# A change to a kernel

A Trainium2 kernel in raw Bass. Each change is traced through the code before it is run; then its result is given, and at the end why.

## The inputs

From the reference program:

~~~python
D_MODEL = 1024
BATCH = 1
SEQ = 2048
DEPTH = 1
N_META = 16
RWKV_HEADS = 16
RWKV_HEAD_DIM = 64
RWKV_WIDTH = RWKV_HEADS * RWKV_HEAD_DIM
LORA_W = 64
LORA_A = 64
SB_HEADS = 16
SB_HEAD_DIM = 64
SB_WIDTH = SB_HEADS * SB_HEAD_DIM
SB_BLOCK = 128
N_BRANCH = 2
RWKV_SHIFT_COLS = 3 * RWKV_WIDTH + LORA_W + LORA_A
IN_SIZES = (RWKV_SHIFT_COLS, RWKV_WIDTH, SB_WIDTH, SB_WIDTH, SB_WIDTH, SB_WIDTH, N_BRANCH * D_MODEL)
IN_COLS = RWKV_SHIFT_COLS + RWKV_WIDTH + 4 * SB_WIDTH + N_BRANCH * D_MODEL
RMS_EPS = 1e-6
GN_EPS = 64e-5
L2_EPS = 1e-12
DECAY_SCALE = 0.6065306597126334
kernel_name = "hybrid_rwkv7_stickbreaking_gated_layer"
_drawn_inputs = setup_inputs
def setup_inputs(seed: int = 0) -> dict:
    key = jax.random.key(seed)
    ks = jax.random.split(key, 18)
    f32 = jnp.float32
    def nrm(k, shape, s):
        return jax.random.normal(k, shape, f32) * s
    return {
        "x": nrm(ks[0], (BATCH, SEQ, D_MODEL), 1.0),
        "meta_tokens": nrm(ks[1], (N_META, D_MODEL), 1.0),
        "pre_norm_g": 1.0 + nrm(ks[2], (DEPTH, D_MODEL), 0.05),
        "post_norm_g": 1.0 + nrm(ks[3], (DEPTH, D_MODEL), 0.05),
        "w_in": nrm(ks[4], (DEPTH, D_MODEL, IN_COLS), D_MODEL ** -0.5),
        "rwkv_mu": jax.random.uniform(ks[5], (DEPTH, RWKV_SHIFT_COLS), f32),
        "rwkv_w0": nrm(ks[6], (DEPTH, RWKV_WIDTH), 0.5),
        "rwkv_w_up": nrm(ks[7], (DEPTH, LORA_W, RWKV_WIDTH), 0.5 * LORA_W ** -0.5),
        "rwkv_a0": nrm(ks[8], (DEPTH, RWKV_WIDTH), 0.5),
        "rwkv_a_up": nrm(ks[9], (DEPTH, LORA_A, RWKV_WIDTH), 0.5 * LORA_A ** -0.5),
        "rwkv_k_k": 0.85 + nrm(ks[10], (DEPTH, RWKV_WIDTH), 0.05),
        "rwkv_k_a": 1.0 + nrm(ks[11], (DEPTH, RWKV_WIDTH), 0.05),
        "rwkv_r_k": nrm(ks[12], (DEPTH, RWKV_HEADS, RWKV_HEAD_DIM), 0.1),
        "rwkv_gn_g": 1.0 + nrm(ks[13], (DEPTH, RWKV_WIDTH), 0.05),
        "rwkv_gn_b": nrm(ks[14], (DEPTH, RWKV_WIDTH), 0.02),
        "w_proj_rwkv": nrm(ks[15], (DEPTH, RWKV_WIDTH, D_MODEL), RWKV_WIDTH ** -0.5),
        "w_proj_sb": nrm(ks[16], (DEPTH, SB_WIDTH, D_MODEL), SB_WIDTH ** -0.5),
        "w_out": nrm(ks[17], (DEPTH, D_MODEL, D_MODEL), D_MODEL ** -0.5),
    }
def setup_inputs(seed=0):
    import zlib
    import numpy as np
    out = dict(_drawn_inputs(seed))
    spreads = {}
    factors = {'rwkv_k_k': 7.411, 'rwkv_gn_b': 4.931}
    for name, (base, spread) in spreads.items():
        noise = np.random.default_rng([zlib.crc32(name.encode()), seed]).standard_normal(out[name].shape)
        drawn = base * np.exp(spread * noise) if base else spread * noise
        out[name] = __import__('jax').numpy.asarray(drawn.astype(out[name].dtype))
    for name, factor in factors.items():
        out[name] = (out[name] * factor).astype(out[name].dtype)
    return out
~~~

## The kernel

This version passes the check below. Parts that the changes do not touch are left out, as marked.

~~~python
from collections import namedtuple
from contextlib import ExitStack
import concourse.bass as bass
from concourse import mybir
ALU = mybir.AluOpType
ACT = mybir.ActivationFunctionType
F32 = mybir.dt.float32
F32R = mybir.dt.float32r
P = 128
D = 1024
SEQ = 2048
META = 16
HEADS = 16
DH = 64
PAIRS = HEADS // 2
KC = D // P
CHUNK = 64
# ... lines 18 to 28 left out
        self.name, self.tok0, self.size = name, tok0, size
# ... lines 30 to 42 left out
def project_phase(nc, sem, t, io, scratch, half):
    SG, RG, N, T0 = half.streams, half.real, half.size, half.tok0
    G, C0 = len(SG), half.tok0 // CHUNK
    NCG = N // CHUNK
# ... lines 47 to 63 left out
    with ExitStack() as ctx:
        sb = lambda name, shape, dt=F32: ctx.enter_context(nc.sbuf_tensor(f"{name}{half.name}", shape, dt))
# ... lines 66 to 74 left out
        keep, grow = sb("keep", [P, NCG, CHUNK + 1]), sb("grow", [P, NCG, CHUNK])
# ... lines 76 to 145 left out
        def _(sp):
# ... lines 147 to 151 left out
            def rows(k):
# ... lines 153 to 173 left out
            def load_x(n):
                row, m, at = tiles[n]
# ... lines 176 to 179 left out
                else:
                    sp.dma_start(x[n % 4], io["x"][row:row + P, :]).then_inc(x_in[n % 4], 16)
            def constant(name, src, done):
                dst = stage[0][:, 0:P] if name == "ones_sum" else t[name][:, :]
                sp.dma_start(dst, io[src]).then_inc(done, 16)
# ... lines 185 to 205 left out
            with sp.Fori(0, PAIRS) as k:
                for j in range(BLOCKS):
# ... lines 208 to 214 left out
                    if j == BKS:
                        store_staged(k, BQ, "q_hi", 0)
                        for g, (at, size) in enumerate(RG):
# ... lines 218 to 220 left out
                            sp.dma_start(scratch["q_lo"][rows(k), c:c + size], q_lo[g][:, 0:size].bitcast(F32)).then_inc(ql_sent, 16)
                    if j == BVS:
                        for g, (at, size) in enumerate(SG):
# ... lines 224 to 226 left out
                            sp.dma_start(scratch["k_hi"][rows(k), c], k_hi[:, at:at + size].bitcast(F32)).then_inc(kh_sent, 16)
                            parted_by(sp, k, AT[BKS] + g)
                            sp.sem_inc(sp_go, 1)
                            sp.dma_start(scratch["k_lo"][rows(k), c], k_lo[:, at:at + size].bitcast(F32)).then_inc(kl_sent, 16)
                    if j == BGR:
                        for g, (at, size) in enumerate(SG):
# ... lines 233 to 242 left out
                            dst = scratch["kb"][c:c + n, :, bass.ds(k, 1), :].rearrange("n p o c -> p n (o c)")
                            sp.dma_start(dst[DH:P, :, :], kb[DH:P, cs, :, :].rearrange("p n a c -> p n (a c)")).then_inc(kb_sent, 16)
                            sp.dma_start(dst[0:DH, :, 0:CHUNK], kb[0:DH, cs, 1, :]).then_inc(kb_sent, 16)
                            sp.dma_start(dst[0:DH, :, CHUNK:], kb[0:DH, cs, 0, :]).then_inc(kb_sent, 16)
# ... lines 247 to 264 left out
                    if j == BM1:
# ... lines 266 to 268 left out
                        sp.dma_start(scratch["v_edge"][e0:e0 + PAIRS, rows(k)], edge[:, :]).then_inc(edge_sent, 16)
# ... lines 270 to 292 left out
        def _(pe):
# ... lines 294 to 301 left out
            def logits(k, g, at, size):
                if g:
                    now(pe, sig_done, k, g - 1)
                else:
                    pe.wait_ge(up_in, 16 * k + 16)
                    pe.wait_ge(edge_out, k + 1)
                    past(pe, bonus_done, k, G - 1)
                    past(pe, vt_out, k, G - 1)
                pe.matmul(low_bank[:, 0:size], up[0:DH, :], lora[0:DH, at:at + size], start=True, stop=True)
                pe.matmul(up_bank[:, 0:size], up[DH:P, :], lora[DH:P, at:at + size], start=True, stop=True).then_inc(logits_pe, 1)
# ... lines 312 to 360 left out
            def turn(n):
                row, m, at = tiles[n]
                pe.wait_ge(normed, n + 1)
                for part in range(2):
# ... lines 365 to 367 left out
                    for c in range(4):
                        first = P * (4 * part + c)
# ... lines 370 to 422 left out
        def _(act):
# ... lines 424 to 449 left out
            def sigmoids(k, g, at, size):
# ... lines 451 to 454 left out
                act.activation(rate[:, at:at + size], up_bank[:, 0:size], ACT.Sigmoid, bias=col(A0)).then_inc(sig_done, 1)
            def decays(k, g, at, size):
                now(act, run_done, k, g)
                act.activation(keep[:, chunks(at, size), 1:], by_chunk(run, at, size), ACT.Exp, scale=-DECAY_SCALE)
                act.activation(grow[:, chunks(at, size), :], by_chunk(run, at, size), ACT.Exp, scale=DECAY_SCALE).then_inc(exp_done, 1)
            def squares(k, g, at, size):
                mixes(act, k, BK, g)
                act.activation(unit[:, at:at + size], mix[1][:, at:at + size], ACT.Square, scale=col(K_K)).then_inc(sq_done, 1)
# ... lines 463 to 472 left out
            def to_stage(k, j, g, size, func):
# ... lines 474 to 477 left out
                dst = stage[s][:, 0:size]
                act.activation(dst.bitcast(F32R) if j == BQ else dst, bank[slot(i)][:, 0:size], func).then_inc(staged, 1)
# ... lines 480 to 499 left out
            def square_sums(n):
                row, m, at = tiles[n]
# ... lines 502 to 508 left out
            def tile_high_part(n):
                row, m, at = tiles[n]
# ... lines 511 to 573 left out
        def _(dve):
# ... lines 575 to 580 left out
            def shift(count, x, b, src, at, size, out, scalar):
# ... lines 582 to 586 left out
                dve.scalar_tensor_tensor(out[:, at + z:at + size], dif[:, z:size], scalar, src[:, z:size], ALU.mult, ALU.add).then_inc(mixed, 1)
# ... lines 588 to 590 left out
            def running(k, g, at, size):
                now(dve, sig_done, k, g)
                w = run[:, at:at + size]
                dve.tensor_tensor_scan(w, t["restart"][:, 0:size], w, 0.0, ALU.mult, ALU.add).then_inc(run_done, 1)
            def receptance(k, g, at, size):
# ... lines 596 to 598 left out
                dve.tensor_tensor(ar[:, chunks(at, size), 1, :], by_chunk(mix[0], at, size),
                                  keep[:, chunks(at, size), 1:], ALU.mult).then_inc(r_done, 1)
# ... lines 601 to 604 left out
            def bonus_terms(k, g, at, size):
                now(dve, kfin_done, k, g)
                sent_all(dve, bg_sent, k, len(RG))
                dve.scalar_tensor_tensor(bonus[:, at:at + size], mix[0][:, at:at + size], col(R_K),
                                         gain[:, at:at + size], ALU.mult, ALU.mult).then_inc(rk_done, 1)
            def unit_keys(k, g, at, size):
# ... lines 611 to 613 left out
                dve.scalar_tensor_tensor(unit[:, at:at + size], mix[1][:, at:at + size], col(K_K),
                                         unit[:, at:at + size], ALU.mult, ALU.mult).then_inc(kk_done, 1)
            def operands(k, g, at, size):
                cs = chunks(at, size)
                now(dve, kk_done, k, g)
                dve.tensor_tensor(ar[:, cs, 0, :], by_chunk(unit, at, size), keep[:, cs, 0:CHUNK], ALU.mult).then_inc(a_done, 1)
# ... lines 620 to 623 left out
                dve.scalar_tensor_tensor(kb[:, cs, 1, :], by_chunk(rate, at, size), -1.0, grow[:, cs, :],
                                         ALU.mult, ALU.mult).then_inc(b_done, 1)
            def bonuses(k, g, at, size):
                now(dve, bonus_pe, k, g)
                mixes(dve, k, BV, g)
                dve.tensor_tensor(bonus[:, at:at + size], low_bank[:, 0:size], mix[2][:, at:at + size],
                                  ALU.mult).then_inc(bonus_done, 1)
# ... lines 631 to 644 left out
            def gates(k, g, at, size):
# ... lines 646 to 648 left out
                gate = stage[store_of(i)][:, 0:size]
                dve.scalar_tensor_tensor(bonus[:, at:at + size], bonus[:, at:at + size], col(GN_B), gate,
                                         ALU.add, ALU.mult).then_inc(bg_done, 1)
                dve.tensor_scalar(gate, gate, col(GN_G), None, ALU.mult).then_inc(gg_done, 1)
            def normalise(n):
                row, m, at = tiles[n]
# ... lines 655 to 657 left out
                dve.tensor_scalar(hn[n % 3][0:m, :], x[n % 4][0:m, :], rinv[0:m, n:n + 1], None, ALU.mult).then_inc(normed, 1)
            def apply_gain(n):
                row, m, at = tiles[n]
# ... lines 661 to 664 left out
                for part in range(2):
                    ks = slice(4 * part, 4 * part + 4)
                    dve.wait_ge(turned, 2 * n + part + 1)
                    dve.tensor_tensor(gained[n % 3][:, ks, 0:m], turn_bank[(2 * n + part) % 3][:, :, 0:m],
                                      t["pre_g"][:, ks].unsqueeze(2).broadcast_to([P, 4, m]), ALU.mult).then_inc(gained_done, 1)
# ... lines 670 to 680 left out
            dve.memset(keep[:, :, 0:1], 1.0).then_inc(preset, 1)
# ... lines 682 to 696 left out
            if opening:
                dve.wait_ge(par_in, 16)
                by_pair = t["par"][:, 0:MU_LORA].rearrange("p (k c) -> p k c", c=N_COLS)
                dve.tensor_scalar(by_pair[:, :, OMKA], by_pair[:, :, K_A], -1.0, 1.0, ALU.mult, ALU.add).then_inc(adjusted, 1)
# ... lines 701 to 734 left out
        def _(pool):
            def final_keys(k, g, at, size):
# ... lines 737 to 740 left out
                pool.tensor_scalar(gain[:, at:at + size], rate[:, at:at + size], col(K_A),
                                   col(OMKA), ALU.mult, ALU.add).then_inc(gain_done, 1)
                now(pool, gain_done, k, g)
                mixes(pool, k, BK, g)
                pool.tensor_tensor(gain[:, at:at + size], gain[:, at:at + size], mix[1][:, at:at + size],
                                   ALU.mult).then_inc(kfin_done, 1)
# ... lines 747 to 749 left out
                pool.tensor_tensor(kb[:, chunks(at, size), 0, :], by_chunk(gain, at, size), grow[:, chunks(at, size), :],
                                   ALU.mult).then_inc(k_done, 1)
            def scaled_units(k, g, at, size):
                now(pool, kk_done, k, g)
                pool.tensor_tensor(rate[:, at:at + size], rate[:, at:at + size], unit[:, at:at + size],
                                   ALU.mult).then_inc(kka_done, 1)
# ... lines 756 to 766 left out
            with pool.Fori(0, PAIRS) as k:
                for g, (at, size) in enumerate(SG):
                    final_keys(k, g, at, size)
                for g, (at, size) in enumerate(SG):
                    scaled_units(k, g, at, size)
                for g, (at, size) in enumerate(SG):
                    value_steps(k, g, at, size)
QT = SEQ // P
GROUP = 4
GROUPS = QT // GROUP
def keys_of(qt):
    return META + P * (qt + 1)
def pieces_of(qt):
    out, end = [], keys_of(qt)
    while end:
        size = min(512, end)
        out.append((end - size, size))
        end -= size
    return out
GROUPS_ALL = HEADS * GROUPS
LEAD = 2
def rank(g):
    turn = g % (2 * GROUPS)
    return min(turn, 2 * GROUPS - 1 - turn)
def merged(slow, fast):
    out, a, b = [], 0, 0
    reach = max(1, len(slow) - LEAD)
    while a < len(slow) or b < len(fast):
        if b >= len(fast) or (a < len(slow) and (a + 1) * len(fast) <= b * reach):
            out.append(slow[a])
            a += 1
        else:
            out.append(fast[b])
            b += 1
    return out
def attention_schedule():
    logits, values = [], []
# ... lines 804 to 813 stand in the diff
            rows.append(("values", g, kt, nv))
            nv += 1
        values.append(rows)
    order = list(logits[0])
    for g in range(GROUPS_ALL):
        turn = g % (2 * GROUPS)
        following = logits[g + 1] if g + 1 < GROUPS_ALL else []
        if 0 < turn < 2 * GROUPS - 1 and rank(g) == 1 and rank(g + 1) == 0 and g + 2 < GROUPS_ALL:
            following = following + logits[g + 2]
        elif rank(g) == 0 and g + 2 < GROUPS_ALL and g:
            after = logits[g + 2 if turn else g + 1]
            middle = len(after) // 2
            following = after[:middle] if turn else after[middle:]
        order += merged(values[g], following)
    return order
def finishing(order, last_values, lag):
    out, steps, due = [], 0, []
    for e in order:
        out.append(e)
        if e[0] == "values":
            steps += 1
            while due and steps >= due[0][1]:
                out.append(("sum", due.pop(0)[0]))
            if e[3] == last_values[e[1]]:
                due.append((e[1], steps + lag + 1))
    return out + [("sum", g) for g, _ in due]
def attention_phase(nc, sem, t, io, scratch):
# ... lines 841 to 847 stand in the diff
        ps = lambda name, shape: ctx.enter_context(nc.psum_tensor(name, shape, F32))
        q_parts = [sb(f"q_parts{b}", [P, SEQ], F32R) for b in range(2)]
        k_high = [sb(f"k_high{b}", [P, META + SEQ], F32R) for b in range(2)]
        k_low = [sb(f"k_low{b}", [P, META + SEQ], F32R) for b in range(2)]
        dv = [sb(f"dv{b}", [P, 1 + QT, DH]) for b in range(2)]
        dv_diag = [sb(f"dv_diag{b}", [P, QT, DH]) for b in range(2)]
        longest = sum(keys_of(qt) for qt in range(QT - GROUP, QT))
        shortest = sum(keys_of(qt) for qt in range(GROUP))
        kept = [sb(f"kept{b}", [P, shortest if b >= 2 else longest]) for b in range(4)]
# ... lines 857 to 863 stand in the diff
        z = [ps(f"z{b}", [P, 512]) for b in range(ZB)]
        turned = [ps(f"turned{b}", [P, 512]) for b in range(TB)]
        acc = [ps(f"acc{b}", [P, 512]) for b in range(2)]
        const_in, cleared = sem("a_const_in"), sem("a_cleared")
        qk_first, v_first = [[sem(f"a_{x}_first{b}") for b in range(len(FIRST_PARTS))] for x in ("qk", "v")]
        qk_in, v_in = [sem(f"a_qk_in{b}") for b in range(2)], [sem(f"a_v_in{b}") for b in range(2)]
# ... lines 870 to 875 stand in the diff
        def reach(eng, s, count):
            if count > 0:
                eng.wait_ge(s, count)
        def head_of(g):
            return g // GROUPS
        def kept_in(g):
            turn = g % (2 * GROUPS)
            if rank(g) == 0:
                return 2 if turn == 0 else 3
            return (turn - 1) % 2
        def kept_earlier(g):
# ... lines 887 to 892 stand in the diff
            return max(0, kt - GROUP * rank(g))
        @block.sync
        def _(sp):
            def load(head, first, last, qk_sem, v_sem):
                u = head % 2
                rows = slice(DH * head, DH * head + DH)
                low, high = slice(0, DH), slice(DH, P)
                qs = slice(P * first, P * last)
                k0 = P * first + (META if first else 0)
                ks, src = slice(k0, P * last + META), slice(PAD + k0, PAD + P * last + META)
                sp.dma_start(q_parts[u][low, qs].bitcast(F32), scratch["q_hi"][rows, qs]).then_inc(qk_sem, 16)
                sp.dma_start(q_parts[u][high, qs].bitcast(F32), scratch["q_lo"][rows, qs]).then_inc(qk_sem, 16)
                for part in (low, high):
                    sp.dma_start(k_high[u][part, ks].bitcast(F32), scratch["k_hi"][rows, src]).then_inc(qk_sem, 16)
                    sp.dma_start(k_low[u][part, ks].bitcast(F32), scratch["k_lo"][rows, src]).then_inc(qk_sem, 16)
                tiles = slice(first, last)
                by_tile = scratch["dv"][CHUNK:TOK, rows].rearrange("(k p) c -> p k c", p=P)
                edge = scratch["v_edge"][:, rows].rearrange("(o k) c -> o k c", o=1)
                if first == 0:
                    sp.wait_ge(cleared, 2)
                    sp.dma_start(dv[u][0:META, 0, :], scratch["dv"][PAD:CHUNK, rows]).then_inc(v_sem, 16)
# ... lines 914 to 919 stand in the diff
            def store_y(g):
# ... lines 921 to 931 stand in the diff
                    load_gate(g + 2)
                if g % (2 * GROUPS) == 0:
                    head = head_of(g) + 1
                    load(head, 0, QT, qk_in[head % 2], v_in[head % 2])
                if g % (2 * GROUPS) == GROUPS - 1 and head_of(g) + 2 < HEADS:
                    head = head_of(g) + 2
                    load(head, 0, QT, qk_in[head % 2], v_in[head % 2])
            for b in range(2):
                sp.wait_ge(y_sent[b], 16 * (GROUPS_ALL // 2))
        @block.tensor
        def _(pe):
            def loads_of(head):
                return (head + 1) // 2 if head % 2 else head // 2
            def queries_and_keys(g):
                head = head_of(g)
                if head == 0:
                    pe.wait_ge(qk_first[min(rank(g), len(FIRST_PARTS) - 1)], 96)
                else:
                    pe.wait_ge(qk_in[head % 2], 96 * loads_of(head))
            def value_steps(g):
                head = head_of(g)
                if head == 0:
# ... lines 954 to 968 stand in the diff
                reach(pe, copied, num - TB + 1)
                at, size = key_tile(kt)
                for r in range(seen_by(g, kt), GROUP):
                    qt = GROUP * rank(g) + r
                    src = place(g, qt) + at
                    mm = pe.transpose(turned[num % TB][0:size, P * r:P * r + P], kept[kept_in(g)][:, src:src + size],
                                      t["identity"][:, :])
                mm.then_inc(turn_done, 1)
            def products(g, kt, num):
                u, half = head_of(g) % 2, DH * ((kt + 1) % 2)
                own = kt - GROUP * rank(g) >= 0
                last = kt >= GROUP * (rank(g) + 1) - 2
                c0 = P * seen_by(g, kt)
                c1 = c0 + P if own else c0
                out, part = acc[g % 2][half:half + DH, :], w[num % WB]
                if c1 < 512:
                    yield out[:, c1:512], dv[u][:, kt + 1, :], part[:, c1:512], kt <= 0, last and not own, not own
                if own:
                    yield out[:, c0:c1], dv_diag[u][:, kt, :], part[:, c0:c1], False, last, True
            def values(pair):
                g, kt, num = pair[-1]
                pe.wait_ge(copied, num + 1)
                if pair[0][1] < 0:
                    value_steps(g)
                    reach(pe, total_done, g - 1)
                left = [list(products(*one)) for one in pair]
                for step in range(2):
                    for mine in left:
                        if step < len(mine):
                            out, lhs, rhs, start, stop, final = mine[step]
                            mm = pe.matmul(out, lhs, rhs, start=start, stop=stop, skip_group_check=True)
                            if final:
                                mm.then_inc(value_done, 1)
            late = []
            def flush(lag):
                while late:
                    g, kt, _ = late[0]
                    size = 1 if kt == GROUP * (rank(g) + 1) - 1 else 2
                    if len(late) < size + lag:
                        break
                    values([late.pop(0) for _ in range(size)])
            for e in order:
                if e[0] == "logits":
                    logits(*e[1:])
                else:
                    turn(*e[1:])
                    late.append(e[1:])
                    flush(LAG)
            flush(0)
        @block.scalar
# ... lines 1019 to 1029 stand in the diff
                    c0 = P * seen_by(g, kt)
                    act.wait_ge(turn_done, num + 1)
                    if num == 0:
                        act.wait_ge(cleared, 2 + WB)
                    reach(act, value_done, num - WB + 1)
                    act.copy(w[num % WB][0:size, c0:512], turned[num % TB][0:size, c0:512]).then_inc(copied, 1)
                else:
                    g = e[1]
                    act.wait_ge(value_done, last_values[g] + 1)
                    reach(act, total_done, g)
# ... lines 1040 to 1074 stand in the diff
                pool.memset(tile[:, 0, :], 0.0).then_inc(cleared, 1)
            for tile in w:
                pool.memset(tile[:, :], 0.0).then_inc(cleared, 1)
LEVELS = [1, 4, 8, 16, 32]
LAST = len(LEVELS)
HP = PAIRS // 2
Programs = namedtuple("Programs", "sync tensor scalar vector gpsimd")
def rwkv_programs(nc, sem, t, io, scratch, tail):
    with ExitStack() as ctx:
        sb = lambda name, shape, dt=F32: ctx.enter_context(nc.sbuf_tensor(name, shape, dt))
        C = CHUNK
        grid = [P, PAIRS, C]
        tri, eye = sb("tri", [P, len(LEVELS), C]), sb("eye2", [P, C])
        full = [sb(f"full{h}", [P, P]) for h in range(2)]
        AR = [sb(f"AR{b}", [P, PAIRS, 2, C]) for b in range(3)]
        KB = [sb(f"KB{b}", [P, PAIRS, 2, C]) for b in range(3)]
        VU = [sb(f"VU{b}", [P, PAIRS, 2, DH]) for b in range(3)]
        KBt = [sb(f"KBt{b}", [P, PAIRS, 2, DH]) for b in range(3)]
# ... lines 1093 to 1096 left out
        TT = [sb(f"TT{b}", grid) for b in range(3)]
# ... lines 1098 to 1101 left out
        sq_high, sq_low = [sb(f"sq_{part}", grid, F32R) for part in ("high", "low")]
# ... lines 1103 to 1107 left out
        names = """const_in zeroed kbt_pe kbt_out st_pe nt_out st_out off_done tt_init t0_out x_pe x_out t_pe t_out tt_out
            r_pe r_out u_pe u_even u_odd s_pe s_sum s_done lv_pe lv_out ys_pe y_pe yc_out sq_out sq_high sq_low var_pe std_done rstd_done
            y_n1 y_n2 y_done"""
        s = {name: sem("r_" + name) for name in names.split()}
        ar_in, kb_in, v_in = [[sem(f"r_{x}_in{b}") for b in range(3)] for x in ("ar", "kb", "v")]
        gate_in, y_sent = [[sem(f"r_{x}{b}") for b in range(3)] for x in ("gate_in", "y_sent")]
        w_first_in, w_next_in = sem("r_w_first_in"), sem("r_w_next_in")
        y_first_in, y_next_in = sem("r_y_first_in"), sem("r_y_next_in")
        first_high, first_low, y_first_high, y_first_low = [sem("r_" + x) for x in (
            "first_high", "first_low", "y_first_high", "y_first_low")]
        def reach(eng, name, count):
            if count > 0:
                eng.wait_ge(s[name], count)
# ... lines 1121 to 1123 left out
        def inside(n, back, first=0):
# ... lines 1125 to 1133 left out
        def sync(sp):
# ... lines 1135 to 1154 left out
            def store(m, b):
                reach(sp, "y_done", m)
                sp.dma_start(scratch["y"][0:D, bass.ds(C * m - C, C)].rearrange("(k p) c -> p k c", p=P),
                             y_out[b][:, :, :]).then_inc(y_sent[b], 16)
# ... lines 1159 to 1185 left out
            for b in range(3):
                sp.sem_inc(y_sent[b], 16)
# ... lines 1188 to 1332 left out
        def scalar(act):
# ... lines 1334 to 1338 left out
            def body(n, b, turn):
# ... lines 1340 to 1349 left out
                for lv in range(1, LAST + 1):
                    if inside(n, 0):
                        for half in range(2):
                            reach(act, "t_pe", 10 * n + 2 * (lv - 1) + half + 1)
                            dst = T2[:, half, 0, :, :] if lv < LAST else TT[b][:, HP * half:HP * half + HP, :]
                            act.copy(dst, p_bank(half)[:, lv // LAST, :, :]).then_inc(s["t_out"], 1)
# ... lines 1356 to 1381 left out
        def vector(dve):
            def body(n, b, turn):
                b1, b2 = (b + 2) % 3, (b + 1) % 3
                def masked(h, src):
                    reach(dve, "nt_out", 2 * n + h + 1)
                    dve.tensor_tensor(scores[h][b][:, :, :], src[:, :, :],
                                      full[h][:, :].unsqueeze(1).broadcast_to([P, PAIRS, P]), ALU.mult).then_inc(s["st_out"], 1)
# ... lines 1389 to 1392 left out
                if inside(n, 1):
                    reach(dve, "r_pe", n)
                    reach(dve, "lv_out", n)
                    dve.tensor_tensor(R[:, :, :], chain[:, :, :], LV[:, :, :], ALU.add).then_inc(s["r_out"], 1)
# ... lines 1397 to 1405 left out
                for lv in range(1, LAST + 1):
                    if inside(n, 0):
                        for half in range(2):
                            reach(dve, "x_pe", 10 * n + 2 * (lv - 1) + half + 1)
                            dve.tensor_tensor(X[:, half, :, :], x_bank(half), eye[:, :].unsqueeze(1).broadcast_to([P, HP, C]),
                                              ALU.add).then_inc(s["x_out"], 1)
                    if lv == 1 and inside(n, 1) and n < NCH:
                        reach(dve, "s_pe", n)
                        reach(dve, "s_done", n - 1)
                        dve.tensor_tensor(S_sum[:, :, :], chain[:, :, :], S[b1][:, :, :], ALU.add).then_inc(s["s_sum"], 1)
# ... lines 1416 to 1432 left out
        def gpsimd(pool):
            def tt(out, a, b, op, name):
                pool.tensor_tensor(out, a, b, op).then_inc(s[name], 1)
            def body(n, b, turn):
# ... lines 1437 to 1439 left out
                if inside(n, 0):
                    reach(pool, "nt_out", 2 * n + 2)
                    for lv in range(1, LAST + 1):
# ... lines 1443 to 1446 left out
                        if lv == 1:
                            reach(pool, "t_pe", 10 * n)
                            reach(pool, "off_done", LAST * n + 1)
                            pool.tensor_tensor(T2[:, :, 1, :, :], off[0][:, :, :].rearrange("p (a k) c -> p a k c", a=2),
                                               eye[:, :].unsqueeze(1).unsqueeze(1).broadcast_to([P, 2, HP, C]),
                                               ALU.add).then_inc(s["tt_init"], 1)
# ... lines 1453 to 1457 left out
                if inside(n, 4, 1):
# ... lines 1459 to 1462 left out
                    pool.wait_ge(y_sent[c], 16 * (m // 3 + (1 if c else 0)))
# ... lines 1464 to 1475 left out
        def settled(eng):
# ... lines 1477 to 1480 left out
            for b in range(3):
                eng.wait_ge(y_sent[b], 16 + 16 * sum(1 for m in range(1, NCH) if m % 3 == b))
# ... lines 1483 to 1491 left out
GT = 512
Y_SLOTS, M_SLOTS, G_SLOTS = 3, 4, KC
GROUPS_T = SEQ // GT
AHEAD = 3
S_STAGES = GROUPS_T
STAGES = 2 * GROUPS_T
def weight_rows(io, wi):
    part, k = divmod(wi, KC)
    src, row = ((io["w_proj"], D), (io["w_proj"], 0), (io["w_out"], 0))[part]
    return src[row + P * k:row + P * k + P, :]
def y_tile(scratch, i):
    stage, k = divmod(i, KC)
    row = (D if stage < S_STAGES else 0) + P * k
    at = GT * (stage % S_STAGES)
# ... lines 1506 to 1520 left out
def tail_programs(nc, sem, t, io, out, scratch, tail, w_rest, mixed, chunks):
# ... lines 1522 to 1524 left out
    m_in = [sem(f"o_m_in{b}") for b in range(2)]
    m_high, m_low, product_o = sem("o_m_high"), sem("o_m_low"), sem("o_product")
    with ExitStack() as ctx:
        sb = lambda name, shape, dt=F32: ctx.enter_context(nc.sbuf_tensor(name, shape, dt))
# ... lines 1529 to 1532 left out
        gate = [sb(f"merge{b}", [P, GT]) for b in range(G_SLOTS)]
        other = [sb(f"other{b}", [P, GT]) for b in range(M_SLOTS)]
        bank = [ctx.enter_context(nc.psum_tensor(f"bb{b}", [P, GT], F32)) for b in range(KC)]
        w_in = [sem(f"b_w_in{b}") for b in range(2)]
        y_in = [sem(f"b_y_in{b}") for b in range(Y_SLOTS)]
        gate_in = [sem(f"b_gate_in{b}") for b in range(G_SLOTS)]
        other_in = [sem(f"b_other_in{b}") for b in range(M_SLOTS)]
        w_high, w_low, y_high, y_low = sem("b_w_high"), sem("b_w_low"), sem("b_y_high"), sem("b_y_low")
        chunk_used, product = sem("b_chunk_used"), sem("b_product")
        gated, added, sent = sem("b_gated"), sem("b_added"), [sem(f"b_sent{b}") for b in range(G_SLOTS)]
# ... lines 1543 to 1553 left out
        def parts(wi):
            part, k = divmod(wi, KC)
# ... lines 1556 to 1590 left out
        def branch_sync(sp):
# ... lines 1592 to 1597 left out
            def load_gate(stage, m):
                row = (D if stage < S_STAGES else 0) + P * m
# ... lines 1600 to 1602 left out
                sp.dma_start(gate[m][:, :], scratch["merge"][row:row + P, at:at + GT]).then_inc(gate_in[m], 16)
# ... lines 1604 to 1632 left out
        def branch_scalar(act):
            def store(stage, m):
# ... lines 1635 to 1639 left out
                act.dma_start(scratch["mixed"][P * m:P * m + P, at:at + GT], gate[m][:, :]).then_inc(sent[m], 16)
# ... lines 1641 to 1721 left out
    with ExitStack() as ctx:
        sb = lambda name, shape, dt=F32: ctx.enter_context(nc.sbuf_tensor(name, shape, dt))
# ... lines 1724 to 1731 left out
        acc = [ctx.enter_context(nc.psum_tensor(f"oo{b}", [P, D], F32)) for b in range(2)]
# ... lines 1733 to 1772 left out
        def output_tensor(pe):
            for n in range(TILES):
# ... lines 1775 to 1778 left out
                for half in range(2):
# ... lines 1780 to 1782 left out
                    for k in range(KC):
                        dst = acc[u][:, cols]
# ... lines 1785 to 1814 left out
def program(nc, io, out):
    with ExitStack() as ctx:
        taken = []
        def sem(name):
            taken.append(nc.alloc_semaphore(name))
            return taken[-1]
# ... lines 1821 to 1825 left out
        scratch = {
            "ar": dram("ar", (NCH, P, PAIRS, 2 * CHUNK)),
            "kb": dram("kb", (NCH, P, PAIRS, 2 * CHUNK)),
            "v_tok": dram("v_tok", (TOK, D)),
            "bg": dram("bg", (NCH - 1, P, PAIRS, CHUNK)),
            "gg": dram("gg", (NCH - 1, P, PAIRS, CHUNK)),
# ... lines 1832 to 1842 left out
        sb = lambda name, shape, dt=F32: ctx.enter_context(nc.sbuf_tensor(name, shape, dt))
        t = {"identity": sb("t_identity", [P, P]), "pre_g": sb("t_pre_g", [P, KC]), "eps": sb("t_eps", [P, 3]),
             "ones_sum": sb("t_ones_sum", [P, P], F32R), "w_end": sb("t_w_end", [P, NCH, PAIRS])}
        with ExitStack() as held:
            keep = lambda name, shape, dt=F32: held.enter_context(nc.sbuf_tensor(name, shape, dt))
# ... lines 1848 to 1859 left out
        with nc.Block() as block:
            @block.sync
            def _(sp):
# ... lines 1863 to 1866 left out
            def _(pe):
# ... lines 1868 to 1871 left out
            def _(act):
# ... lines 1873 to 1876 left out
            def _(dve):
# ... lines 1878 to 1881 left out
            def _(pool):
# ... lines 1883 to 1885 left out
def kernel(x, meta_tokens, pre_norm_g, post_norm_g, w_in, rwkv_mu, rwkv_w0, rwkv_w_up, rwkv_a0, rwkv_a_up,
# ... lines 1887 to 1909 left out
    before, upto = j < i, j <= i
# ... lines 1911 to 1930 left out
    for name, a in {**given, **constants}.items():
        arrays["in_" + name] = np.ascontiguousarray(a)
        io[name] = nc.dram_tensor("in_" + name, a.shape, mybir.dt.from_np(a.dtype), kind="ExternalInput").ap()
# ... lines 1934 to 1937 left out
~~~

## The check

Each version is built for the chip and then run in the instruction-level simulator with its race detector on. The run must end, and the outputs must be finite and agree with the reference within bounds. A version can fail by a data race, a semaphore race, a deadlock, NaN or inf, wrong values, a read of memory that it has not written, or a refusal by the build. The simulator fills memory that was never written with NaN and refuses most reads of bytes that still belong to an earlier tile.

## Change 1, to the kernel above

~~~diff
--- before.py
+++ after.py
@@ -804,10 +804,12 @@
     nl = nv = 0
     for g in range(GROUPS_ALL):
         rows = []
-        for qt in range(GROUP * rank(g), GROUP * (rank(g) + 1)):
-            for k0, size in pieces_of(qt):
-                rows.append(("logits", g, qt, k0, size, nl))
-                nl += 1
+        for qt in range(GROUP * rank(g), GROUP * (rank(g) + 1), 2):
+            mine, next_tile = pieces_of(qt), pieces_of(qt + 1)
+            for i in range(len(next_tile)):
+                pieces = [(x, *some[i]) for x, some in ((qt, mine), (qt + 1, next_tile)) if i < len(some)]
+                rows.append(("logits", g, [(*piece, nl + j) for j, piece in enumerate(pieces)]))
+                nl += len(pieces)
         logits.append(rows)
         rows = []
         for kt in range(-1, GROUP * (rank(g) + 1)):
@@ -841,7 +843,7 @@
     order = attention_schedule()
     LAG, ZB, TB, KB, WB = 3, 2, 4, 4, 8
     FIRST_PARTS = [(0, GROUP), (GROUP, 2 * GROUP), (2 * GROUP, QT)]
-    last_logits = {e[1]: e[5] for e in order if e[0] == "logits"}
+    last_logits = {e[1]: e[2][-1][3] for e in order if e[0] == "logits"}
     last_values = {e[1]: e[3] for e in order if e[0] == "values"}
     with ExitStack() as ctx:
         sb = lambda name, shape, dt=F32: ctx.enter_context(nc.sbuf_tensor(name, shape, dt))
@@ -857,7 +859,7 @@
         keep = [sb(f"keep{b}", [P, 512]) for b in range(KB)]
         w = [sb(f"w{b}", [P, 512]) for b in range(WB)]
         low_half = sb("low_half", [DH, 512])
-        total = sb("total", [DH, 512])
+        q_again = [sb(f"q_again{b}", [P, 512], F32R) for b in range(2)]
         gate = [sb(f"gate{b}", [DH, 512]) for b in range(2)]
         y = [sb(f"y_sb{b}", [DH, 512]) for b in range(2)]
         hidden = sb("hidden", [P, 512])
@@ -870,6 +872,7 @@
         logits_done, keep_done, scanned = sem("a_logits"), sem("a_keep"), sem("a_scanned")
         turn_done, copied, value_done = sem("a_turned"), sem("a_copied"), sem("a_values")
         half_done, total_done, y_done = sem("a_half"), sem("a_total"), sem("a_y")
+        again_in = [sem(f"a_again_in{b}") for b in range(2)]
         gate_in = [sem(f"a_gate_in{b}") for b in range(2)]
         y_sent = [sem(f"a_y_sent{b}") for b in range(2)]
         block = ctx.enter_context(nc.Block())
@@ -887,6 +890,12 @@
             return next((e for e in range(g - 1, -1, -1) if kept_in(e) == kept_in(g)), None)
         def place(g, qt):
             return sum(keys_of(x) for x in range(GROUP * rank(g), qt))
+        scan_earlier, latest = {}, {}
+        for e in order:
+            if e[0] == "logits":
+                for qt, _, _, num in e[2]:
+                    scan_earlier[num] = latest.get((e[1], qt))
+                    latest[e[1], qt] = num
         def key_tile(kt):
             return (0, META) if kt < 0 else (META + P * kt, P)
         def seen_by(g, kt):
@@ -914,6 +923,9 @@
                 sp.dma_start(dv[u][:, first + 1:last + 1, :], by_tile[:, tiles, :]).then_inc(v_sem, 16)
                 sp.dma_start(dv_diag[u][0:P - 1, tiles, :], by_tile[0:P - 1, tiles, :]).then_inc(v_sem, 16)
                 sp.dma_start(dv_diag[u][P - 1:P, tiles, :], edge[:, tiles, :]).then_inc(v_sem, 16)
+            def load_again(g):
+                row, at = DH * head_of(g), 512 * rank(g)
+                sp.dma_start(q_again[g % 2][DH:P, :].bitcast(F32), scratch["q_hi"][row:row + DH, at:at + 512]).then_inc(again_in[g % 2], 16)
             def load_gate(g):
                 row, at = D + DH * head_of(g), 512 * rank(g)
                 sp.dma_start(gate[g % 2][:, :], scratch["gates"][row:row + DH, at:at + 512]).then_inc(gate_in[g % 2], 16)
@@ -921,11 +933,16 @@
                 row, at = D + DH * head_of(g), 512 * rank(g)
                 sp.dma_start(scratch["y"][row:row + DH, at:at + 512], y[g % 2][:, :]).then_inc(y_sent[g % 2], 16)
             sp.dma_start(hidden[:, :], io["hidden"]).then_inc(const_in, 16)
+            load_again(0)
+            load_again(1)
             for p, (first, last) in enumerate(FIRST_PARTS):
                 load(0, first, last, qk_first[p], v_first[p])
             load_gate(0)
             load_gate(1)
             for g in range(GROUPS_ALL):
+                if g + 2 < GROUPS_ALL:
+                    sp.wait_ge(logits_done, last_logits[g] + 1)
+                    load_again(g + 2)
                 sp.wait_ge(y_done, g + 1)
                 store_y(g)
                 if g + 2 < GROUPS_ALL:
@@ -954,15 +971,20 @@
                     pe.wait_ge(v_first[min(rank(g), len(FIRST_PARTS) - 1)], 64 if rank(g) == 0 else 48)
                 else:
                     pe.wait_ge(v_in[head % 2], 64 * loads_of(head))
-            def logits(g, qt, k0, size, num):
+            def logits(g, pieces):
                 u = head_of(g) % 2
-                if k0 + size == keys_of(qt) and qt % GROUP == 0:
+                if any(k0 + size == keys_of(qt) and qt % GROUP == 0 for qt, k0, size, _ in pieces):
                     queries_and_keys(g)
-                reach(pe, keep_done, num - ZB + 1)
-                out = z[num % ZB][:, 0:size]
-                queries = q_parts[u][:, P * qt:P * qt + P]
-                pe.matmul(out, queries, k_high[u][:, k0:k0 + size], start=True, stop=False)
-                pe.matmul(out, queries, k_low[u][:, k0:k0 + size], start=False, stop=True).then_inc(logits_done, 1)
+                    pe.wait_ge(again_in[g % 2], 16 * (g // 2) + 16)
+                reach(pe, keep_done, pieces[-1][3] - ZB + 1)
+                for qt, k0, size, num in pieces:
+                    pe.matmul(z[num % ZB][:, 0:size], q_parts[u][:, P * qt:P * qt + P], k_high[u][:, k0:k0 + size],
+                              start=True, stop=False)
+                for x, (qt, k0, size, num) in enumerate(pieces):
+                    part = slice(0, DH) if x == 0 else slice(DH, P)
+                    at = P * (qt % GROUP)
+                    queries = q_parts[u][part, P * qt:P * qt + P] if x == 0 else q_again[g % 2][part, at:at + P]
+                    pe.matmul(z[num % ZB][:, 0:size], queries, k_low[u][part, k0:k0 + size], start=False, stop=True).then_inc(logits_done, 1)
             def turn(g, kt, num):
                 if kt < 0:
                     pe.wait_ge(scanned, last_logits[g] + 1)
@@ -1019,11 +1041,11 @@
         def _(act):
             for e in finishing(order, last_values, LAG):
                 if e[0] == "logits":
-                    _, g, qt, k0, size, num = e
-                    act.wait_ge(logits_done, num + 1)
-                    reach(act, scanned, num - KB + 1)
-                    act.activation(keep[num % KB][:, 0:size], z[num % ZB][:, 0:size], ACT.Sigmoid,
-                                   scale=-DH ** -0.5).then_inc(keep_done, 1)
+                    for qt, k0, size, num in e[2]:
+                        act.wait_ge(logits_done, num + 1)
+                        reach(act, scanned, num - KB + 1)
+                        act.activation(keep[num % KB][:, 0:size], z[num % ZB][:, 0:size], ACT.Sigmoid,
+                                       scale=-DH ** -0.5).then_inc(keep_done, 1)
                 elif e[0] == "values":
                     _, g, kt, num = e
                     _, size = key_tile(kt)
@@ -1040,35 +1062,36 @@
                     act.copy(low_half[:, :], acc[g % 2][DH:P, :]).then_inc(half_done, 1)
         @block.vector
         def _(dve):
+            def scan(g, qt, k0, size, num):
+                at = place(g, qt)
+                end = at + k0 + size
+                first = k0 + size == keys_of(qt)
+                dve.wait_ge(keep_done, num + 1)
+                if first and qt % GROUP == 0 and kept_earlier(g) is not None:
+                    dve.wait_ge(turn_done, last_values[kept_earlier(g)] + 1)
+                if not first:
+                    dve.wait_ge(scanned, scan_earlier[num] + 1)
+                data = keep[num % KB][:, 0:size][:, ::-1]
+                dst = kept[kept_in(g)][:, end - size:end][:, ::-1]
+                if first:
+                    dve.tensor_tensor_scan(dst, data, hidden[:, 512 - size:][:, ::-1], 1.0,
+                                           ALU.mult, ALU.max).then_inc(scanned, 1)
+                else:
+                    dve.tensor_tensor_scan(dst, data, data, kept[kept_in(g)][:, end:end + 1],
+                                           ALU.mult, ALU.bypass).then_inc(scanned, 1)
             dve.wait_ge(const_in, 16)
             for e in finishing(order, last_values, LAG):
                 if e[0] == "logits":
-                    _, g, qt, k0, size, num = e
-                    at = place(g, qt)
-                    end = at + k0 + size
-                    first = k0 + size == keys_of(qt)
-                    dve.wait_ge(keep_done, num + 1)
-                    if first and qt % GROUP == 0 and kept_earlier(g) is not None:
-                        dve.wait_ge(turn_done, last_values[kept_earlier(g)] + 1)
-                    if not first:
-                        dve.wait_ge(scanned, num)
-                    data = keep[num % KB][:, 0:size][:, ::-1]
-                    dst = kept[kept_in(g)][:, end - size:end][:, ::-1]
-                    if first:
-                        dve.tensor_tensor_scan(dst, data, hidden[:, 512 - size:][:, ::-1], 1.0,
-                                               ALU.mult, ALU.max).then_inc(scanned, 1)
-                    else:
-                        dve.tensor_tensor_scan(dst, data, data, kept[kept_in(g)][:, end:end + 1],
-                                               ALU.mult, ALU.bypass).then_inc(scanned, 1)
+                    for piece in e[2]:
+                        scan(e[1], *piece)
                 elif e[0] == "sum":
                     g = e[1]
                     dve.wait_ge(half_done, g + 1)
-                    reach(dve, y_done, g)
-                    dve.tensor_tensor(total[:, :], acc[g % 2][0:DH, :], low_half[:, :], ALU.add).then_inc(total_done, 1)
+                    reach(dve, y_sent[g % 2], 16 * (g // 2))
+                    dve.tensor_tensor(y[g % 2][:, :], acc[g % 2][0:DH, :], low_half[:, :], ALU.add).then_inc(total_done, 1)
                     dve.wait_ge(total_done, g + 1)
                     dve.wait_ge(gate_in[g % 2], 16 * (g // 2 + 1))
-                    reach(dve, y_sent[g % 2], 16 * (g // 2))
-                    dve.tensor_tensor(y[g % 2][:, :], total[:, :], gate[g % 2][:, :], ALU.mult).then_inc(y_done, 1)
+                    dve.tensor_tensor(y[g % 2][:, :], y[g % 2][:, :], gate[g % 2][:, :], ALU.mult).then_inc(y_done, 1)
         @block.gpsimd
         def _(pool):
             for tile in dv:
~~~

### Trace

1. Diff, in order.
 - `attention_schedule`: logits events become rows of one or two pieces `(qt, k0, size, num)`.
 - `last_logits`: now reads `e[2][-1][3]`.
 - SBUF: `total` goes; `q_again[0..1]` `[128,512]` F32R comes.
 - New semaphores `again_in[0..1]`, and new tables `scan_earlier`, `latest`.
 - SP: `load_again(0)` and `load_again(1)` early; `load_again(g + 2)` in the group loop behind `logits_done`.
 - PE `logits`: wait on `again_in`; full-row matmuls with `k_high`, then 64-row matmuls with `k_low` into `z[num % 2]`.
 - ACT: loops over the pieces.
 - DVE: `scan` uses `scan_earlier`; the sum is written into `y[g % 2]`.

2. Rows and numbers. Rank 0: keys are 144, 272, 400, 528, so the piece counts are 1, 1, 1, 2. Pair (0,1) gives one row (nums 0,1). Pair (2,3) gives two: nums 2,3, then the lone piece of tile 3, num 4. That is 3 rows and 5 numbers. Rank 3: tile 12 has 1680 keys (4 pieces) and tile 15 has 2064 (5 pieces). Pair (14,15) has 1936 and 2064 keys, so 4 and 5 pieces, and the last row is single. The last row's last piece holds the group's largest number, so `last_logits` is right.

3. Are z banks reused too soon? For pair n, n+1 the wait is `keep_done >= n`, so all earlier pieces have left both banks. For a lone n it is `keep_done >= n-1`, freeing piece n-2. Within a pair the banks differ. The two 64-row matmuls are different row tiles, which the Trainium skill's PSUM page forbids in one bank; here they write z[n%2] and z[(n+1)%2]. Each bank also has its own `start=True`, so neither clears the other's bits. Closed.

4. Values. The full-row matmul gives q_hi·k_hi + q_lo·k_hi. The second gives q_hi·k_lo, from `q_parts` rows 0:64 or `q_again` rows 64:128, with `k_low` loaded into both halves. Only q_lo·k_lo drops, a second-order term. `load_again` fills rows 64:128, the only rows read, at columns 512·rank; PE reads 128·(qt%4). Both operands start at the same partition and have the same type. A lone tile-3 piece takes x == 0 and `q_parts`, which is also right.

5. DVE chain. Tile 3's second piece, num 4, waits for `scanned >= scan_earlier[4] + 1 = 4`, the piece num 3. The `kept` column it starts from is therefore written. `keep[num % 4]` is guarded by `scanned >= num-3`. Only the first tile of a group waits for old transposes, but DVE takes that wait before all the others. Closed.

6. Sum. `y[g % 2]` is written after `y_sent[g % 2] >= 16*(g//2)`: for g=2 that is 16, the store of group 0. `total_done` separates the two DVE operations. `acc` and `low_half` are still released by `total_done`. The old `y_done` wait guarded `total`, which is gone. Closed.

7. Space. `q_again` costs 4096 bytes and `total` returned 2048, a growth of 2048 bytes per partition. The printed attention buffers come to about 177,920 bytes against roughly 208 KiB. Held buffers on omitted lines cannot be added.

8. Semaphore and reuse of `q_again`. Group g's copy is replaced only after `logits_done >= last_logits[g] + 1`, and PE matmuls complete in program order. PE passes `again_in[g % 2] >= 16*(g//2)+16` before that load is issued, so two loads never share the count in flight. No race here.

9. Does every `load_again` get issued in time? SP's iteration g begins with `sp.wait_ge(logits_done, last_logits[g] + 1)`, then `load_again(g + 2)`, then `sp.wait_ge(y_done, g + 1)`. So load g+2 also stands behind iteration g-1's wait, `y_done >= g`, which is the output of group g-1. First trip: load 2 stands at iteration 0, behind no y wait. A middle one: logits[5] come during values[4], and load 5 needs `y_done >= 3`, group 2, whose sum falls in values[3]. That closes for ordinary turns.

10. The exception is the turn at rank 0. For g=6: turn 6, rank 1, rank(7)=0, so `following = following + logits[g + 2]`, that is logits[7] + logits[8]. Load 8 is issued in SP iteration 6, behind iteration 5's `y_done >= 6`, so it needs the sum of group 5. Where does that sum stand against logits[8]?

11. Run `merged` for g=6. slow has kt -1..7, 9 events; fast has 3+3 = 6; reach = 9-2 = 7. A value step is taken when (a+1)·6 <= b·7.
 - a=0: needs b=1, then value 0.
 - a=1: 12 > 7, b=2, 12 <= 14, value 1.
 - a=2: 18 > 14, b=3, 18 <= 21, value 2.
 - a=3: 24 > 21, so fast[3] is taken, the first row of logits[8].
 Thus logits[8] starts after three value steps of group 6.

12. Run `finishing`. The last value step of group 5 makes steps = S and queues `("sum", 5)` at S+3+1 = S+4. It is emitted after the fourth value step of group 6. ACT and DVE therefore meet logits[8] row 0 before sum 5.

13. Close the ring. PE at logits[8] row 0 has qt=0 and k0+size=144, so it waits for `again_in[0] >= 16*4+16 = 80`. Loads 0, 2, 4, 6 give 64, and the fifth is load 8. SP cannot reach it: it stands at `y_done >= 6`. That increment comes from DVE's sum 5. DVE is in `scan` of logits[8], waiting for `keep_done`; ACT waits for `logits_done` of the same piece, and ACT's copy for sum 5 (`half_done`) also lies behind it. PE makes no such increment until `again_in` rises. The cycle is PE, SP, DVE, ACT, PE.

14. Could an earlier load save it? Only `load_again(0)` and `load_again(1)` stand outside the loop, so no. The engine streams are in order, so timing cannot help. Group 9, begun during values[7], has the same shape, needing y of group 6.

15. Weighing: the arithmetic, banks, scans and buffer reuse close. The ring at group 8 holds on every schedule and should stop the run before any output can be compared. The forecast is a deadlock.

Verdict before the run: it deadlocks (chance of passing: 4 in 100).

### Result

The version deadlocked.

~~~text
DeadlockException: Deadlock detected!
simulate(): machine quiescent with 5 timeline(s) still parked — deadlock:
  Core 0: PE waits for SP, SP waits for DVE, DVE waits for ACT, ACT waits for PE.
  The program has branches, so an instruction said to be still to come may never run.
  Core 0: PE is stuck at I-5773 (EventSemaphore, just before kernel.py:981): a_again_in0 (Sem121) is 64 and must be >= 80. SP I-4608 (DMACopy, kernel.py:928) would add 16, but comes 2 instructions after I-4605, where SP is stuck; 27 more instructions would add to it.
  Core 0: SP is stuck at I-4605 (DMACopy, kernel.py:934): a_y (Sem120) is 5 and must be >= 6. DVE I-16242 (TensorTensor, kernel.py:1094) would add 1, but comes 6 instructions after I-16233, where DVE is stuck; 58 more instructions would add to it.
  Core 0: DVE is stuck at I-16233 (EventSemaphore, just before kernel.py:1077): a_keep (Sem113) is 88 and must be >= 89. ACT I-12061 (Activation, kernel.py:1047) would add 1, but comes 1 instruction after I-12060, where ACT is stuck; 615 more instructions would add to it.
  Core 0: ACT is stuck at I-12060 (EventSemaphore, just before kernel.py:1047): a_logits (Sem112) is 88 and must be >= 89. PE I-5776 (Matmult, kernel.py:987) would add 1, but comes 3 instructions after I-5773, where PE is stuck; 615 more instructions would add to it.
  ... the rest is left out
~~~

## Trying a fix

Step 13's ring, as run: PE needs `a_again_in0` at 80 and has 64, the fifth load (load 8); SP holds at `a_y` 5 of 6; DVE at `a_keep` and ACT at `a_logits`, both 88 of 89. Load 8 must precede iteration 5's `y_done` wait.

~~~diff
--- before.py
+++ after.py
@@ -940,8 +940,10 @@
             load_gate(0)
             load_gate(1)
+            sp.wait_ge(logits_done, last_logits[0] + 1)
+            load_again(2)
             for g in range(GROUPS_ALL):
-                if g + 2 < GROUPS_ALL:
-                    sp.wait_ge(logits_done, last_logits[g] + 1)
-                    load_again(g + 2)
+                if g + 3 < GROUPS_ALL:
+                    sp.wait_ge(logits_done, last_logits[g + 1] + 1)
+                    load_again(g + 3)
                 sp.wait_ge(y_done, g + 1)
                 store_y(g)
~~~

Load 8 now follows the logits of group 6 and only `y_done >= 5`; both precede logits[8] in the order. Load 9 needs sum 5, emitted before values[7]. Each buffer still waits for its previous group's logits, so `again_in` never counts two loads. The new risk is SP waiting for logits[g + 1] before storing group g, but those logits need gates, stores and heads only from earlier iterations. A race the deadlock hid remains possible. Chance of passing: 85 in 100.

The patched version passed the check.

The run confirms that the reordered loads end the deadlock, and no second fault showed; the patched version was not run on a chip. The patch cures the fault and keeps the change whole. It adds a wait in SP's queue: the store of group g and `load_gate(g + 2)` now also stand behind a wait for the logits of group g + 1, which `y_done >= g + 1` already implied. "Load 8 must precede" holds for SP's queue; a queue without the `y_done` waits is another place.

## Why change 1 failed

One in-order queue may not put a reload behind an output that the merged schedule emits after the first use of that reload. The rule comes from the code and the message. The Trainium skill's page on debugging hangs lists unsatisfiable semaphore waits as a cause, so a chip would hang too (not run). In the passing kernel, the logits of group 8 waited for query and key loads of SP's iteration 3, behind only `y_done >= 4`.

The trace in hindsight. The forecast of the trace was right. Steps 9 to 13 decided it, and they hold: step 9 put the reloads behind earlier `y_done` waits, steps 11 and 12 set `logits[8]` before the sum of group 5, and step 13 closed the ring. Step 14's further ring at group 9 follows from the printed schedule but lies beyond the first stop, so it was not run; the patched version issues load 9 in iteration 6, behind `y_done >= 6`, which removes it. The patched version's pass supports the closings on values, banks and the scan chain in the simulator. Step 7 said openly that held buffers are on omitted lines.

To carry over. When a change makes an engine wait for a reload issued from a queue that also waits for finished outputs, compare the reload's place with the merged schedule at its deepest look-ahead, here `logits[g + 2]`, and check that no output ahead of the reload comes later in that schedule than the first use of the reload.
